# Final RMSNorm statistics: epsilon and the mean factor folded into the accumulator and the reducing matmul, with the last sums and transposes reordered at the kernel's tail

A Trainium2 kernel in Tile, reviewed for correctness before it was run.

## The reference

~~~python
import math
import jax, jax.numpy as jnp
from jax import lax
import numpy as np
D_MODEL = 1024
BATCH = 1
SEQ = 512
DEPTH = 1
DEC_BATCH = 8
DEC_SEQ = 4
PAST_LEN = 4096
PAGE_SIZE = 128
D_RNN = D_MODEL
N_LRU_BLOCKS = 8
LRU_BLOCK = D_RNN // N_LRU_BLOCKS
CONV_LRU = 4
LRU_C = 8.0
N_HEADS = 8
N_KV = 2
HEAD_DIM = D_MODEL // N_HEADS
WINDOW = 128
N_BUCKETS = 32
MAX_EXACT = N_BUCKETS // 2
MAX_DISTANCE = 128
D_FF = 4 * D_MODEL
CONV_FF = 3
EPS = 1e-6
Q_COLS = N_HEADS * HEAD_DIM
KV_COLS = N_KV * HEAD_DIM
IN_COLS = D_RNN + Q_COLS + 2 * KV_COLS + 2 * D_MODEL
kernel_name = "hawk_swa_sink_convffn_step"
def _rmsnorm(x, g):
    x32 = x.astype(jnp.float32)
    y = x32 * lax.rsqrt(jnp.mean(x32 * x32, axis=-1, keepdims=True) + EPS) * g.astype(jnp.float32)
    return y.astype(x.dtype)
def _causal_dwconv(x, prev, w, b):
    width = w.shape[0]
    xx = jnp.concatenate([prev.astype(x.dtype), x], axis=1)
    y = lax.conv_general_dilated(xx, w[:, None, :].astype(x.dtype), window_strides=(1,), padding='VALID',
                                 dimension_numbers=('NWC', 'WIO', 'NWC'), feature_group_count=x.shape[-1])
    return y + b.astype(x.dtype), xx[:, -(width - 1):]
def _rg_lru(x, h0, wr, br, wi, bi, lam, pos0):
    B, T, _ = x.shape
    x32 = x.astype(jnp.float32)
    xb = x32.reshape(B, T, N_LRU_BLOCKS, LRU_BLOCK)
    r = jax.nn.sigmoid(jnp.einsum('btnc,ncd->btnd', xb, wr.astype(jnp.float32)).reshape(B, T, D_RNN) + br.astype(jnp.float32))
    i = jax.nn.sigmoid(jnp.einsum('btnc,ncd->btnd', xb, wi.astype(jnp.float32)).reshape(B, T, D_RNN) + bi.astype(jnp.float32))
    log_a = -LRU_C * r * jax.nn.softplus(-lam.astype(jnp.float32))
    a = jnp.exp(log_a)
    mult = jnp.sqrt(jnp.maximum(-jnp.expm1(2.0 * log_a), 0.0))
    pos = pos0 + jnp.arange(T)
    mult = jnp.where((pos == 0)[None, :, None], 1.0, mult)
    bterm = mult * (i * x32)
    bterm = jnp.concatenate([bterm[:, :1] + a[:, :1] * h0.astype(jnp.float32)[:, None], bterm[:, 1:]], axis=1)
    def combine(left, right):
        a1, b1 = left
        a2, b2 = right
        return a1 * a2, a2 * b1 + b2
    _, h = lax.associative_scan(combine, (a, bterm), axis=1)
    return h.astype(x.dtype), h[:, -1]
def _t5_bucket(d):
    n = jnp.maximum(d, 0)
    nf = jnp.maximum(n, 1).astype(jnp.float32)
    large = MAX_EXACT + (jnp.log(nf / MAX_EXACT) / math.log(MAX_DISTANCE / MAX_EXACT)
                         * (N_BUCKETS - MAX_EXACT)).astype(jnp.int32)
    large = jnp.minimum(large, N_BUCKETS - 1)
    return jnp.where(n < MAX_EXACT, n, large)
def _band_attention(qb, kb, vb, d, valid, sink, rel_bias):
    B, N, Tq, H, HD = qb.shape
    Tk = kb.shape[2]
    G = H // N_KV
    qg = qb.reshape(B, N, Tq, N_KV, G, HD)
    s = jnp.einsum('bnqkgd,bnskd->bnkgqs', qg, kb).astype(jnp.float32) * (HD ** -0.5)
    bias = rel_bias.astype(jnp.float32)[_t5_bucket(d)]
    bias = jnp.transpose(bias, (2, 0, 1)).reshape(N_KV, G, Tq, Tk)
    s = jnp.where(valid[None, :, None, None], s + bias, -jnp.inf)
    sk = sink.astype(jnp.float32).reshape(1, 1, N_KV, G, 1, 1)
    m = jnp.maximum(jnp.max(s, axis=-1, keepdims=True), sk)
    p = jnp.exp(s - m)
    p = p / (jnp.sum(p, axis=-1, keepdims=True) + jnp.exp(sk - m))
    o = jnp.einsum('bnkgqs,bnskd->bnqkgd', p.astype(vb.dtype), vb)
    return o.reshape(B, N * Tq, H * HD)
def _mixer(h, lru_h0, lru_conv_prev, k_cache, v_cache, pos0, w_in, conv_w, conv_b, wr, br, wi, bi, lam,
           w_lru_o, w_attn_o, w_out, sink, rel_bias):
    B, T, _ = h.shape
    proj = h @ w_in
    c0 = D_RNN
    c1 = c0 + Q_COLS
    c2 = c1 + KV_COLS
    c3 = c2 + KV_COLS
    xr, q, k, v, g = jnp.split(proj, [c0, c1, c2, c3], axis=-1)
    g_lru, g_attn = jnp.split(g, 2, axis=-1)
    xc, conv_state = _causal_dwconv(xr, lru_conv_prev, conv_w, conv_b)
    lru_out, h_last = _rg_lru(xc, lru_h0, wr, br, wi, bi, lam, pos0)
    q = q.reshape(B, T, N_HEADS, HEAD_DIM)
    k = k.reshape(B, T, N_KV, HEAD_DIM)
    v = v.reshape(B, T, N_KV, HEAD_DIM)
    if k_cache is None:
        nb = T // WINDOW
        qb = q.reshape(B, nb, WINDOW, N_HEADS, HEAD_DIM)
        def blocks(z):
            zpad = jnp.concatenate([jnp.zeros((B, WINDOW) + z.shape[2:], z.dtype), z], axis=1)
            prev = zpad[:, :T].reshape(B, nb, WINDOW, N_KV, HEAD_DIM)
            cur = z.reshape(B, nb, WINDOW, N_KV, HEAD_DIM)
            return jnp.concatenate([prev, cur], axis=2)
        kb, vb = blocks(k), blocks(v)
        d = (jnp.arange(WINDOW)[:, None] + WINDOW) - jnp.arange(2 * WINDOW)[None, :]
        in_band = (d >= 0) & (d < WINDOW)
        key_exists = (jnp.arange(nb)[:, None, None] > 0) | (jnp.arange(2 * WINDOW)[None, None, :] >= WINDOW)
        valid = in_band[None] & key_exists
        attn = _band_attention(qb, kb, vb, d, valid, sink, rel_bias)
        k_state, v_state = k[:, -WINDOW:], v[:, -WINDOW:]
    else:
        kk = jnp.concatenate([k_cache.astype(k.dtype), k], axis=1)
        vv = jnp.concatenate([v_cache.astype(v.dtype), v], axis=1)
        d = (jnp.arange(T)[:, None] + WINDOW) - jnp.arange(WINDOW + T)[None, :]
        valid = ((d >= 0) & (d < WINDOW))[None]
        attn = _band_attention(q[:, None], kk[:, None], vv[:, None], d, valid, sink, rel_bias)
        k_state, v_state = kk[:, -WINDOW:], vv[:, -WINDOW:]
    merged = jax.nn.sigmoid(g_lru) * (lru_out @ w_lru_o) + jax.nn.sigmoid(g_attn) * (attn @ w_attn_o)
    return merged @ w_out, h_last, conv_state, k_state, v_state
def _conv_ffn(h, prev, w_up, conv_w, conv_b, w_down):
    u = h @ w_up
    u, conv_state = _causal_dwconv(u, prev, conv_w, conv_b)
    val, gate = jnp.split(u, 2, axis=-1)
    return (jax.nn.gelu(gate, approximate=True) * val) @ w_down, conv_state
def _layer(x, lru_h0, lru_conv_prev, k_cache, v_cache, ffn_prev, pos0, l,
           norm_mix_pre, norm_mix_post, norm_ffn_pre, norm_ffn_post, w_in, conv_lru_w, conv_lru_b,
           lru_wr, lru_br, lru_wi, lru_bi, lru_lambda, w_lru_o, w_attn_o, w_out, attn_sink, rel_bias,
           w_up, ffn_conv_w, ffn_conv_b, w_down):
    m, h_last, conv_state, k_state, v_state = _mixer(
        _rmsnorm(x, norm_mix_pre[l]), lru_h0, lru_conv_prev, k_cache, v_cache, pos0,
        w_in[l], conv_lru_w[l], conv_lru_b[l], lru_wr[l], lru_br[l], lru_wi[l], lru_bi[l], lru_lambda[l],
        w_lru_o[l], w_attn_o[l], w_out[l], attn_sink[l], rel_bias)
    x = x + _rmsnorm(m, norm_mix_post[l])
    f, ffn_state = _conv_ffn(_rmsnorm(x, norm_ffn_pre[l]), ffn_prev, w_up[l], ffn_conv_w[l], ffn_conv_b[l], w_down[l])
    x = x + _rmsnorm(f, norm_ffn_post[l])
    return x, h_last, conv_state, k_state, v_state, ffn_state
def setup_inputs(seed: int = 0) -> dict:
    key = jax.random.key(seed)
    ks = jax.random.split(key, 32)
    nrm = lambda k, shape, s: s * jax.random.normal(k, shape, jnp.float32)
    u = jax.random.uniform(ks[20], (DEPTH, D_RNN), jnp.float32, 0.9, 0.999)
    sa = u ** (1.0 / LRU_C)
    return {
        "x_prompt": nrm(ks[0], (BATCH, SEQ, D_MODEL), 1.0),
        "x_sample": nrm(ks[1], (DEC_BATCH, DEC_SEQ, D_MODEL), 1.0),
        "state_lru_h": nrm(ks[2], (DEPTH, DEC_BATCH, D_RNN), 0.5),
        "state_lru_conv": nrm(ks[3], (DEPTH, DEC_BATCH, CONV_LRU - 1, D_RNN), 1.0),
        "cache_win_k": nrm(ks[4], (DEPTH, DEC_BATCH, WINDOW, N_KV, HEAD_DIM), 1.0),
        "cache_win_v": nrm(ks[5], (DEPTH, DEC_BATCH, WINDOW, N_KV, HEAD_DIM), 1.0),
        "state_ffn_conv": nrm(ks[6], (DEPTH, DEC_BATCH, CONV_FF - 1, 2 * D_FF), 1.0),
        "norm_mix_pre": 1.0 + nrm(ks[7], (DEPTH, D_MODEL), 0.05),
        "norm_mix_post": 1.0 + nrm(ks[8], (DEPTH, D_MODEL), 0.05),
        "norm_ffn_pre": 1.0 + nrm(ks[9], (DEPTH, D_MODEL), 0.05),
        "norm_ffn_post": 1.0 + nrm(ks[10], (DEPTH, D_MODEL), 0.05),
        "w_in": nrm(ks[11], (DEPTH, D_MODEL, IN_COLS), D_MODEL ** -0.5),
        "conv_lru_w": nrm(ks[12], (DEPTH, CONV_LRU, D_RNN), CONV_LRU ** -0.5),
        "conv_lru_b": nrm(ks[13], (DEPTH, D_RNN), 0.01),
        "lru_wr": nrm(ks[14], (DEPTH, N_LRU_BLOCKS, LRU_BLOCK, LRU_BLOCK), LRU_BLOCK ** -0.5),
        "lru_br": nrm(ks[15], (DEPTH, D_RNN), 0.1),
        "lru_wi": nrm(ks[16], (DEPTH, N_LRU_BLOCKS, LRU_BLOCK, LRU_BLOCK), LRU_BLOCK ** -0.5),
        "lru_bi": nrm(ks[17], (DEPTH, D_RNN), 0.1),
        "lru_lambda": jnp.log(sa) - jnp.log1p(-sa),
        "w_lru_o": nrm(ks[18], (DEPTH, D_RNN, D_MODEL), D_RNN ** -0.5),
        "w_attn_o": nrm(ks[19], (DEPTH, Q_COLS, D_MODEL), Q_COLS ** -0.5),
        "w_out": nrm(ks[21], (DEPTH, D_MODEL, D_MODEL), D_MODEL ** -0.5),
        "attn_sink": nrm(ks[22], (DEPTH, N_HEADS), 1.0),
        "rel_bias": nrm(ks[23], (N_BUCKETS, N_HEADS), 0.5),
        "w_up": nrm(ks[24], (DEPTH, D_MODEL, 2 * D_FF), D_MODEL ** -0.5),
        "ffn_conv_w": nrm(ks[25], (DEPTH, CONV_FF, 2 * D_FF), CONV_FF ** -0.5),
        "ffn_conv_b": nrm(ks[26], (DEPTH, 2 * D_FF), 0.01),
        "w_down": nrm(ks[27], (DEPTH, D_FF, D_MODEL), D_FF ** -0.5),
    }
def reference(x_prompt, x_sample, state_lru_h, state_lru_conv, cache_win_k, cache_win_v, state_ffn_conv,
              norm_mix_pre, norm_mix_post, norm_ffn_pre, norm_ffn_post, w_in, conv_lru_w, conv_lru_b,
              lru_wr, lru_br, lru_wi, lru_bi, lru_lambda, w_lru_o, w_attn_o, w_out, attn_sink, rel_bias,
              w_up, ffn_conv_w, ffn_conv_b, w_down):
    weights = (norm_mix_pre, norm_mix_post, norm_ffn_pre, norm_ffn_post, w_in, conv_lru_w, conv_lru_b,
               lru_wr, lru_br, lru_wi, lru_bi, lru_lambda, w_lru_o, w_attn_o, w_out, attn_sink, rel_bias,
               w_up, ffn_conv_w, ffn_conv_b, w_down)
    bp = x_prompt.shape[0]
    yp, ys = x_prompt, x_sample
    p_h, p_c, p_k, p_v, p_f = [], [], [], [], []
    s_h, s_c, s_k, s_v, s_f = [], [], [], [], []
    for l in range(DEPTH):
        yp, h1, c1, k1, v1, f1 = _layer(
            yp, jnp.zeros((bp, D_RNN), jnp.float32), jnp.zeros((bp, CONV_LRU - 1, D_RNN), yp.dtype),
            None, None, jnp.zeros((bp, CONV_FF - 1, 2 * D_FF), yp.dtype), 0, l, *weights)
        p_h.append(h1); p_c.append(c1); p_k.append(k1); p_v.append(v1); p_f.append(f1)
        ys, h2, c2, k2, v2, f2 = _layer(
            ys, state_lru_h[l], state_lru_conv[l], cache_win_k[l], cache_win_v[l], state_ffn_conv[l],
            PAST_LEN, l, *weights)
        s_h.append(h2); s_c.append(c2); s_k.append(k2); s_v.append(v2); s_f.append(f2)
    return (yp, ys,
            jnp.stack(p_h), jnp.stack(p_c), jnp.stack(p_k), jnp.stack(p_v), jnp.stack(p_f),
            jnp.stack(s_h), jnp.stack(s_c), jnp.stack(s_k), jnp.stack(s_v), jnp.stack(s_f))
_drawn_inputs = setup_inputs
def setup_inputs(seed=0):
    import zlib
    import numpy as np
    out = dict(_drawn_inputs(seed))
    spreads = {}
    factors = {'ffn_conv_b': 6.958}
    for name, (base, spread) in spreads.items():
        noise = np.random.default_rng([zlib.crc32(name.encode()), seed]).standard_normal(out[name].shape)
        drawn = base * np.exp(spread * noise) if base else spread * noise
        out[name] = __import__('jax').numpy.asarray(drawn.astype(out[name].dtype))
    for name, factor in factors.items():
        out[name] = (out[name] * factor).astype(out[name].dtype)
    return out
~~~

## The kernel before

This version passed the check below.

Parts that the change does not touch are left out, as marked.

~~~python
import math
from contextlib import ExitStack
import numpy as np
import concourse.bass as bass
import concourse.tile as tile
from concourse import mybir
from concourse.masks import make_identity
from concourse._compat import with_exitstack
F32 = mybir.dt.float32
F32R = mybir.dt.float32r
AF = mybir.ActivationFunctionType
ALU = mybir.AluOpType
AX = mybir.AxisListType
P = 128
D = 1024
KD = D // P
SEQ = 512
DB = 8
DT = 4
NS = DB * DT
NT = SEQ + NS
HALF = ((0, 256), (256, NT))
HALF2 = ((0, 272), (272, NT))
HN = 272
BP = SEQ - HN
NH = 8
NKV = 2
HD = 128
WIN = 128
NBK = 32
DFF = 4096
FLAT = SEQ + 7 * DB
FLATU = SEQ + 6 * DB
NEG = -1.0e30
EPS = 1e-6
SCALE = HD ** -0.5
SKEY = 2 * WIN + NKV * NS
S_BUFS = 52
W_BUFS = 12
T_BUFS = 10
RAW_BUFS = 5
SLOT = 568
CH = 4
CHAIN = 10
AHEAD = 4
LOADS = 10
DN_LOADS = 5
APART_S = 30
PLACES = (("a12", "p3", "p1", "a22"), ("a12", "p3", "p1"), ("a12", "p3", "p1"), ("a12",))
E_BUFS = 5
RG_APART = 0
APART = ()
DN_BUFS = 2
SUMS = (4, 3)
NORM_TICKS = (3, 1)
E_AHEAD = {3: 1, 4: 2, 5: 3, 6: 5, 7: 7}
YS = (0.5, 0.5)
HP = 150
NSTART = (1, 0.5)
X1_DVE = (5, 7)
YA = (0.5, 0.5)
YB = (0.5, 0.5)
EARLY = 4
PLAIN = 6
GROUP = (16, 17, 18, 19)
ATTN = (13, 15, 16, 18, 20, 21, 23, 25, 27, 28, 30, 32, 34, 36, 38, 40)
SAMPLE = (38, 42)
GA_TICK = 47
WARM = 6
FILL = 3
KV_TICK = 10
FIRST_LATE = 55
GATES = (55, 57, 59, 61, 73, 74, 75, 76)
EXPS = (64, 64, 65, 66, 79, 79, 80, 81)
SCANS = (67, 68, 69, 71, 82, 83, 84, 85)
GL_TICK = 85
# ... lines 77 to 115 left out
def hawk_step(ctx, tc, I, O):
    nc = tc.nc
    act, dve, pool, pe = nc.scalar, nc.vector, nc.gpsimd, nc.tensor
    keep = ctx.enter_context(tc.tile_pool(name="const", bufs=1))
    sp = ctx.enter_context(tc.tile_pool(name="slots", bufs=S_BUFS))
    wp = ctx.enter_context(tc.tile_pool(name="wsplit", bufs=W_BUFS))
    tp = ctx.enter_context(tc.tile_pool(name="temps", bufs=T_BUFS))
    rp = ctx.enter_context(tc.tile_pool(name="raw", bufs=RAW_BUFS))
    smp = ctx.enter_context(tc.tile_pool(name="small", bufs=4))
    psm = ctx.enter_context(tc.tile_pool(name="psm", bufs=3, space=bass.MemoryType.PSUM))
    psx = ctx.enter_context(tc.tile_pool(name="psx", bufs=5, space=bass.MemoryType.PSUM))
    drp = ctx.enter_context(tc.tile_pool(name="scratch", bufs=1, space=bass.MemoryType.DRAM))
    ctx.enter_context(tc.manual_schedule(engines={pe.engine}))
    mixer = ExitStack()
    cp = mixer.enter_context(tc.tile_pool(name="mixer_const", bufs=1))
    mixer.enter_context(tc.manual_schedule(engines={act.engine, dve.engine, pool.engine}))
    def S(name, dt=F32):
        return sp.tile([P, SLOT], dt, tag="s", name=name)
    def T(name, dt=F32):
        return tp.tile([P, FLAT + 4], dt, tag="t", name=name)
    def RAW(name):
        return rp.tile([P, D], F32, tag="raw", name=name)
    def PM(name):
        return psm.tile([P, 512], F32, tag="mm", name=name)
    def PX(name):
        return psx.tile([P, 512], F32, tag="aux", name=name)
    def SM(name, shape, tag="sm"):
        return smp.tile(shape, F32, tag=tag, name=name)
    def f32(ap):
        return ap.bitcast(F32)
    def mm(out, l, r, start, stop):
        pe.matmul(out, l, r, start=start, stop=stop)
    def sub(out, a, b):
        dve.tensor_tensor(out=out, in0=a, in1=b, op=ALU.subtract)
    def mul(out, a, b):
        dve.tensor_tensor(out=out, in0=a, in1=b, op=ALU.mult)
    def add(out, a, b):
        dve.tensor_tensor(out=out, in0=a, in1=b, op=ALU.add)
    def stt(out, a, s_, b, op0, op1):
        dve.scalar_tensor_tensor(out=out, in0=a, scalar=s_, in1=b, op0=op0, op1=op1)
    side, now, serial, late, last = [], [0], [0], [], []
    def start_at(t, gen):
        serial[0] += 1
        side.append([t, serial[0], gen])
    def sides():
        for e in sorted((e for e in side if e[0] <= now[0]), key=lambda e: e[:2]):
            try:
                e[0] = now[0] + (next(e[2]) or 1)
            except StopIteration:
                side.remove(e)
    def tick(target=0, dt=1):
        now[0] += dt
        todo = late[:]
        late.clear()
        split = [wsplit_hi(u) for u in wclaim(target)]
        first = (sides,) if now[0] < FIRST_LATE else ()
        for f in (*first, *todo, *((sides,) if not first else ())):
            f()
        for u in split:
            wsplit_lo(*u)
        for f in last:
            f()
        last.clear()
    def flush():
        while side or late:
            tick()
    ones = keep.tile([P, P], F32, name="ones")
    pool.memset(ones, 1.0)
    ident = keep.tile([P, P], F32, name="ident")
    make_identity(nc, ident)
    epst = keep.tile([P, 1], F32, name="epst")
    pool.memset(epst, EPS)
    w_in, w_up, w_dn = I["w_in"][0], I["w_up"][0], I["w_down"][0]
    def wsrc(key):
        kind = key[0]
        if kind in ("wr", "wi"):
            return I["lru_" + kind][0, 4 * key[1]:4 * key[1] + 4].rearrange("n c d -> c n d")
        w = {"in": w_in, "lo": I["w_lru_o"][0], "ao": I["w_attn_o"][0], "out": I["w_out"][0]}[kind]
        c = key[-1]
        return w[:, c * P:(c + 1) * P].rearrange("(k p) n -> p k n", p=P)
    qkv_order = (*GROUP, *range(8, 16))
    order = [("in", c) for c in qkv_order]
    mix_order = [*range(28, 36), *range(8)]
    order += [("in", c) for c in mix_order[:15]] + [("wg", 0)] + [("in", c) for c in mix_order[15:]]
    order += [("ao", c) for c in range(8)] + [("wg", 1)]
    order += [("in", 20 + c) for c in range(8)]
    order += [("lo", c) for c in range(8)]
    order += [("out", c) for c in range(8)]
    wpos = {k: i for i, k in enumerate(order)}
    in_slots = {("out", c) for c in range(3, 8)}
    wraw, wunits, wnext = {z: None for z in range(4)}, {}, [8]
    def wname(i):
        return "_".join(str(z) for z in order[i])
    def wload(i):
        key = order[i]
        raw = wraw[i] = rp.tile([P, KD, P], F32, tag="raw", name="raw_" + wname(i))
        if key[0] == "wg":
            for z, nme in enumerate(("lru_wr", "lru_wi")):
                nc.sync.dma_start(out=raw[:, 4 * z:4 * z + 4, :],
                                  in_=I[nme][0, 4 * key[1]:4 * key[1] + 4].rearrange("n c d -> c n d"))
        else:
            nc.sync.dma_start(out=raw, in_=wsrc(key))
    def wclaim(target):
        target = min(target, 2 * len(order))
        for i in range(len(wraw), min(len(order), (target + 1) // 2 + 2)):
            if target:
                wload(i)
# ... lines 223 to 225 left out
    def wsplit_hi(un):
        i, u = un // 2, un % 2
        hl = []
        for x in "hl":
# ... lines 230 to 232 left out
            else:
                t_ = wp.tile([P, 4, P], F32R, tag="w", name=f"w{x}{u}_{wname(i)}")
# ... lines 235 to 242 left out
    def gload(q):
        graw[q] = rp.tile([P, 2, 4 * P], F32, tag="raw", name=f"raw_group{q}")
# ... lines 245 to 248 left out
    def ghigh(q, g, copy):
        hl = []
        for x in "hl":
            nm = f"w{x}{g}_group{q}"
            hl.append(wp.tile([P, 4, P], F32R, tag="w", name=nm) if q < 2 else
# ... lines 254 to 266 left out
    class Full:
        def __init__(self, name, half=HALF):
            self.name, self.half, self.t = name, half, {}
        def alloc(self, k):
            new = S if k or self.name not in APART else (lambda nm, dt: cp.tile([P, SLOT], dt, name=nm))
            self.t[k] = (new(f"{self.name}H{k}", F32R), new(f"{self.name}L{k}", F32R))
            return self.t[k]
        def get(self, k, a, j):
            lo, hi = self.half[a]
            return self.t[k][j][:, lo:hi]
    class Pairs:
        half = HALF2
        def __init__(self, name):
            self.name, self.t = name, {}
        def get(self, k, a, j):
            if (k // 2, a) not in self.t:
                self.t[k // 2, a] = [S(f"{self.name}{x}{k // 2}_{a}", F32R) for x in "HL"]
            return self.t[k // 2, a][j][:, (k % 2) * HN:(k % 2 + 1) * HN]
    def mmhalf(ps, key, X, a, ks=range(KD), js=range(3)):
        n = X.half[a][1] - X.half[a][0]
        for j_ in (js,) if len(js) == 3 else [(j,) for j in js]:
            for k in ks:
                for j, (w, x) in enumerate(((0, 0), (0, 1), (1, 0))):
                    if j in j_:
                        mm(ps[:, :n], wpart(key, k, w), X.get(k, a, x), k == 0 and j == 0, k == KD - 1 and j == 2)
    def step(key, X, a, done, target=None, look=2, quick=False):
        ps = PM("pm" + "_".join(str(z) for z in key) + f"_{a}")
        if quick:
            mmhalf(ps, key, X, a, range(4))
# ... lines 296 to 306 left out
    TOK = [(i * P, P, xp[i * P:(i + 1) * P, :]) for i in range(4)] + [(SEQ, NS, xs)]
    rows_a = cp.tile([32, P], F32, name="rows_a")
    warm = keep.tile([P, 1], F32, name="warm")
    act.dma_start(out=rows_a[0:8, :], in_=I["norm_mix_pre"].rearrange("o (k p) -> (o k) p", p=P))
    act.activation(warm, epst, AF.Sqrt)
    xt = {}
    def xload(i, z):
# ... lines 314 to 321 left out
    relx = cp.tile([NBK + 1, NH], F32, name="relx")
# ... lines 323 to 340 left out
    pv = keep.tile([P, 96], F32, name="pv")
    pw = PX("ps_warm")
    ps0 = PX("ps_rows_a0")
    def warm_up(n):
        for z in range(n):
            mm(pw[:, (z % 4) * P:(z % 4 + 1) * P], ones, ones, True, True)
    warm_up(WARM)
    pe.transpose(ps0[:, 0:8], rows_a[0:8, :], ident[0:8, 0:8])
    G_PRE, G_POST, G_FPRE, G_FPOST, C_W, C_B, C_BR, C_BI, C_LAM = 0, 8, 16, 24, 32, 64, 72, 80, 88
    dve.tensor_copy(pv[:, 0:8], ps0[:, 0:8])
    def newton_rstd(r, v, s_, sq):
        act.activation(s_, sq, AF.Sqrt, scale=1.0 / D, bias=epst)
        dve.tensor_scalar(v, sq, 1.0 / D, EPS, ALU.mult, ALU.add)
        dve.reciprocal(r, s_)
        mul(s_, r, r)
        stt(s_, s_, -0.5, v, ALU.mult, ALU.mult)
        stt(r, s_, 1.5, r, ALU.add, ALU.mult)
    h = Full("h")
    for k in range(KD):
        h.alloc(k)
    sq4 = cp.tile([P, 4, 5], F32, name="sq4")
    dve.memset(sq4[:, 0, :], 1.0)
    dve.memset(sq4[:, 1:4, :], 0.0)
    ss = cp.tile([P, 4, 5], F32, name="ss")
    rsc = cp.tile([P, 4], F32, name="rsc")
    dg_x = T("dg_x")
    rep = cp.tile([P, NT], F32, name="rep")
    xtd = drp.tile([KD, P, NT], F32, name="xtd")
# ... lines 369 to 383 left out
    def hsplit(k, a, ps):
        g = pv[:, G_PRE + k:G_PRE + k + 1]
        act.activation(h.get(k, a, 0), ps, AF.Copy, scale=g)
        stt(h.get(k, a, 1), ps, g, f32(h.get(k, a, 0)), ALU.mult, ALU.subtract)
    kept_x = []
    def xkeep(ks, lo, hi, src, copy):
# ... lines 390 to 403 left out
    def highs(q):
        for z in range(2):
            k = 2 * q + z
            act.activation(h.get(k, 0, 0), pta[q][:, z * 256:(z + 1) * 256], AF.Copy,
                           scale=pv[:, G_PRE + k:G_PRE + k + 1])
    def lows(q):
        for z in range(2):
            k = 2 * q + z
            stt(h.get(k, 0, 1), pta[q][:, z * 256:(z + 1) * 256], pv[:, G_PRE + k:G_PRE + k + 1],
                f32(h.get(k, 0, 0)), ALU.mult, ALU.subtract)
    def keep_a(q):
        xkeep(slice(2 * q, 2 * q + 2), 0, 256, pta[q][:, 0:512], act.copy if q % 2 else dve.tensor_copy)
    ptb = {}
    def keep_b(k):
        xkeep(slice(k, k + 1), 256, NT, ptb.pop(k)[:, :288], act.copy if k % 2 else dve.tensor_copy)
    def trans_b(ks, keep=True):
        for k in ks:
            ps = ptb[k] = PX(f"ps_tb{k}")
            for i in (2, 3, 4):
                pe.transpose(ps[:, (i - 2) * P:(i - 1) * P], xtile(i, k), ident)
            hsplit(k, 1, ps[:, :288])
        if keep:
            keep_bs(ks)
    def keep_bs(ks):
# ... lines 428 to 436 left out
    def row_scales():
        last.append(lambda: xsquares(0))
        yield 3
        for i in (1, 2):
            last.append(lambda i=i: xsquares(i))
            yield
        last.extend(lambda i=i: xsquares(i) for i in (3, 4))
        last.append(roots)
        yield 2
        px = [PX(f"ps_rep{a}") for a in range(2)]
        for a in range(2):
            mm(px[a][:, 0:HN], ones, dg_x[:, a * HN:(a + 1) * HN], True, True)
        for a in range(2):
            act.copy(rep[:, a * HN:(a + 1) * HN], px[a][:, 0:HN])
    rows_b = cp.tile([64, P], F32, name="rows_b")
    fv = keep.tile([P, 256], F32, name="fv")
    rows_f = cp.tile([P, 2, P], F32, name="rows_f")
    cc = cp.tile([P, 8], F32, name="cc")
    cneg = cp.tile([P, 8], F32, name="cneg")
    la = cp.tile([P, 8], F32, name="la")
    lz = cp.tile([P, 8], F32, name="lz")
    lz2 = cp.tile([P, 8], F32, name="lz2")
    st_rows = []
    stT = cp.tile([P, KD, 32], F32, name="stT")
    def params():
# ... lines 462 to 475 left out
        act.activation(la, lam, AF.Abs)
        act.activation(la, la, AF.Exp, scale=-1.0)
        dve.tensor_scalar(lz, la, 2.0, None, ALU.add)
        dve.reciprocal(lz, lz)
# ... lines 480 to 494 left out
    sinkb = cp.tile([P, NH], F32, name="sinkb")
    sink8 = cp.tile([NH, 1], F32, name="sink8")
    hsel = cp.tile([NH, P], F32, name="hsel")
    sinkr = cp.tile([P, 1], F32, name="sinkr")
    lt = cp.tile([P, DB // 2, NH, DT], F32, name="lt")
    rel4 = cp.tile([P, NH], F32, name="rel4")
    biasS = cp.tile([P, 2, SKEY], F32, name="biasS")
    rscr = drp.tile([NH, 3 * WIN], F32, name="rscr")
    rrep = drp.tile([NH, P, 3 * WIN], F32, name="rrep")
# ... lines 504 to 522 left out
    def attn_tables():
        ps = PX("ps_ohp")
        mm(ps[:NH, 0:3 * WIN], relx, ohp, True, True)
        yield
        rvec = T("rvec")[:NH, 0:3 * WIN]
# ... lines 528 to 532 left out
    def sample_tables():
# ... lines 534 to 544 left out
        ps = PX("ps_bs")
        mm(ps[:, 0:SKEY], lt.rearrange("p b h t -> p (b h t)"), ohs, True, True)
        mm(ps[:, 384:385], hsel, sink8, True, True)
        yield
        dve.tensor_copy(sinkr, ps[:, 384:385])
# ... lines 550 to 563 left out
    qs = cp.tile([P, DB, NH, DT], F32, name="qs")
    kn = cp.tile([P, NKV, NS], F32, name="kn")
    vn = cp.tile([P, NKV, NS], F32, name="vn")
    Q, K, V, A = Full("q"), Full("k"), Full("v"), Full("a")
    def split_ps(X, k, a, ps):
        n = HALF[a][1] - HALF[a][0]
        act.activation(X.get(k, a, 0), ps[:, :n], AF.Copy)
        sub(X.get(k, a, 1), ps[:, :n], f32(X.get(k, a, 0)))
    def q_done(hd, a, ps):
# ... lines 573 to 575 left out
        if a == 1:
            mul(qs[:, :, hd, :], ps[:, 256:288].rearrange("p (b t) -> p b t", b=DB),
                rep[:, SEQ:NT].rearrange("p (b t) -> p b t", b=DB))
    kvt = {}
    def k_out(kv, t_):
        px = PX(f"pk{kv}")
        pe.transpose(px[:, 0:P], t_[:, 384:512], ident)
        yield
        ko = SM(f"kout{kv}", [P, P])
        dve.tensor_copy(ko, px[:, 0:P])
        pool.dma_start(out=O["p_win_k"][0, 0, :, kv, :], in_=ko)
        yield
    def kv_done(kv, a, ps, nm, scaled):
        lo, hi = HALF[a]
        if a == 0:
            kvt[nm, kv] = T(f"{nm}{kv}")
        t_ = kvt[nm, kv]
        act.activation(t_[:, lo:hi], ps[:, :hi - lo], AF.Copy)
        if a == 1:
            def scale():
                mul(t_[:, 0:NT], t_[:, 0:NT], rep)
                scaled(kv, t_)
# ... lines 598 to 693 left out
    vnt = cp.tile([NKV * NS, HD], F32, name="vnt")
# ... lines 695 to 776 left out
    stage = cp.tile([P, KD, 36], F32, name="stage")
    L = Full("l", HALF2)
# ... lines 779 to 808 left out
    def gates(c):
# ... lines 810 to 812 left out
        rg[c] = cp.tile([P, SLOT], F32, name=f"rg{c}") if c < RG_APART else S(f"rg{c}")
# ... lines 814 to 863 left out
    def lru_states():
        o_t = rp.tile([36, D], F32, tag="raw", name="lru_rows")
# ... lines 866 to 904 left out
    def first_group():
        accs = [(PX if z == 3 else PM)(f"pm_group{z}") for z in range(4)]
        def prod(q, z, js):
            mmhalf(accs[z], order[z], h, 0, (2 * q, 2 * q + 1), js)
        def splits(q):
# ... lines 910 to 1001 left out
    M = Pairs("m")
# ... lines 1003 to 1016 left out
    mixer.close()
    def stats(acc, nch, nm, more=None):
        ps = PX("pst_" + nm)
        for z in range(nch):
# ... lines 1021 to 1033 left out
    def spread(dg, n, nm):
        rep = PX("rep_" + nm)
        mm(rep[:, :n], ones, dg[:, :n], True, True)
        return rep
    def sq_sum(acc, src, n, first, nm):
        if first:
            act.activation(acc[:, :n], src, AF.Square)
# ... lines 1041 to 1046 left out
    fp = ctx.enter_context(tc.tile_pool(name="ffn", bufs=1))
    pd = ctx.enter_context(tc.tile_pool(name="rawdn", bufs=DN_BUFS))
    trans = ExitStack()
    npool = trans.enter_context(tc.tile_pool(name="norm2", bufs=1))
    parts = {}
    def part_pool(which):
        if not parts:
            trans.close()
            parts["e"] = ctx.enter_context(tc.tile_pool(name="parts", bufs=E_BUFS))
            parts["p"] = ctx.enter_context(tc.tile_pool(name="psums", bufs=2))
        return parts[which]
    def EP(name):
        return part_pool("e").tile([P, HN], F32, tag="e", name=name)
    B = {}
# ... lines 1061 to 1071 left out
    x1d = drp.tile([KD, P, NT], F32, name="x1d")
# ... lines 1073 to 1076 left out
    def norm_chain(a, acc):
# ... lines 1078 to 1124 left out
        with tc.high_priority(offset=HP):
            rep = spread(dg, n, f"f{a}")
            def normed(c, dst):
                stt(dst, x1[c][:, lo:hi], pv[:, G_FPRE + c:G_FPRE + c + 1], rep[:, :n], ALU.mult, ALU.mult)
            def first(k2):
                return h2f[k2][:, 0:2 * HN]
            if a == 0:
# ... lines 1132 to 1145 left out
            for k2 in range(5):
                if k2 < 4:
                    n2[k2] = npool.tile([P, 2 * HN], F32, name=f"h2t{k2}")
# ... lines 1149 to 1159 left out
            for k in range(2):
                sub(first(k), first(k), second(k))
                stt(t2[k], first(k), -1.0, second(2 + k), ALU.mult, ALU.subtract)
                yield 0.5
            for k in range(2):
                add(first(2 + k), first(2 + k), t2[k])
                yield 0.5
            high("t2", lambda k: t2[k])
# ... lines 1168 to 1170 left out
            for k in range(2):
                sub(second(k), second(k), second(2 + k))
                yield 0.5
            for nm, src in (("t3", second), ("t1", first), ("t4", lambda k: first(2 + k))):
                high(nm, src)
                yield 0.5
                low(nm, src)
                yield 0.5
    def out_done(c, acc):
        def f(a, ps):
# ... lines 1181 to 1186 left out
            with tc.high_priority(offset=4 * HP):
                sq_sum(acc, ps[:, :n], n, False, f"wo{a}_{c}")
                act.activation(mt[c][:, lo:hi], ps[:, :n], AF.Copy)
        return f
    QL = 32 // CH - 1
    XOF = {"a11": "b11", "a12": "b21", "p2": "t2", "p3": "t3", "p1": "t1", "p4": "b22", "a22": "t4"}
# ... lines 1193 to 1196 left out
    for p_ in range(EARLY, 32):
# ... lines 1198 to 1203 left out
        for x in todo_:
            plan.append(x)
            ready[p_] = len(plan) + CHAIN + 3
            due += x in places
            while due and halves_ and len(plan) >= ready.get(CH * halves_[0][1] + CH - 1, len(plan) + 1):
                plan.append(halves_.pop(0))
                due -= 1
    plan += halves_
    apart = {x[1] for x, y in zip(plan, plan[1:]) if x[0] == "s" and x[2] == "p1" and y[0] == "s"}
    units = [("e", early[z + y], u) for z in range(0, len(early), 2) for u in range(2) for y in range(2)]
    nearly = len(units)
    units += [x[:3] for x in plan if x[0] == "s" or x[3] == 0] + [("dn", QL, c) for c in range(8)]
    raws, usplit, used = {}, {}, [0, 0, 0, 0]
# ... lines 1217 to 1224 left out
    def load(key, eng=nc.sync):
# ... lines 1226 to 1228 left out
        if key[0] == "dn" and key[1] == QL:
            c = key[2] // 2 * 2
            both = rp.tile([P, CH, 2 * P], F32, tag="raw", name=nm)
# ... lines 1232 to 1234 left out
            return
        if key[2] == "s" and key[1] >= APART_S:
            raws[key] = [S(f"{nm}{z}")[:, 0:512].rearrange("p (k n) -> p k n", k=4) for z in range(2)]
            src = w_up[:, key[1] * P:(key[1] + 1) * P].rearrange("(z k p) n -> z p k n", z=2, p=P)
# ... lines 1239 to 1241 left out
        if key[0] == "dn":
            _, q, c = key
            raws[key] = raw = (S(nm)[:, 0:512].rearrange("p (k n) -> p k n", k=CH) if q == QL - 1 and c > 4 else
                               pd.tile([P, CH, P], F32, tag="d", name=nm))
            src = w_dn[q * CH * P:(q + 1) * CH * P, c * P:(c + 1) * P]
        else:
            raws[key] = raw = rp.tile([P, KD, P], F32, tag="raw", name=nm)
# ... lines 1249 to 1262 left out
    def sums(p_, part):
        w = {nm: source(("s", p_, nm)) for nm in ("p1", "p2", "p4", "a22")}
        if part == 0:
            raws["p3", p_] = part_pool("p").tile([P, 4, P], F32, tag="p", name=f"p3_{p_}")
# ... lines 1267 to 1271 left out
    def do_high(key):
        src, hl = source(key), []
        for x in "hl":
            nm = f"w{x}_" + "_".join(str(z) for z in key)
            if key[0] == "dn" and key[1] == QL or key[0] == "e" and units.index(key) >= W_BUFS // 2:
                t_ = S(nm, F32R)[:, 0:512].rearrange("p (k n) -> p k n", k=4)
            else:
                t_ = wp.tile([P, 4, P], F32R, tag="w", name=nm)
# ... lines 1280 to 1282 left out
    def do_low(key):
        hl, src = usplit[key]
        sub(hl[1], src, f32(hl[0]))
        usplit[key] = hl
    sumq = sorted((i - SUMS[part], key[1], part) for i, key in enumerate(units) for part in range(2)
                  if key[0] == "s" and key[2] == "p2")
    def ahead(n, lag=1):
        def upto_(z, m, f):
            while used[z] < min(m, len(units)):
                f(units[used[z]])
                used[z] += 1
        upto_(3, n + DN_LOADS, lambda key: [load(r) for r in needs(key) if key[0] == "dn"])
        upto_(0, n + LOADS, lambda key: [load(r) for r in needs(key) if key[0] != "dn"])
        while used[2] < min(n, len(units)):
            m = used[2] + 1
            upto_(2, m, do_high)
            upto_(1, m - lag, do_low)
        upto_(1, n - lag, do_low)
        while sumq and sumq[0][0] <= n + 1:
            sums(*sumq.pop(0)[1:])
    at = [0]
# ... lines 1304 to 1306 left out
    sfT = fp.tile([P, KD, 16, 8], F32, name="sfT")
    stage_p = fp.tile([P, KD, 2, 8], F32, name="stage_p")
# ... lines 1309 to 1317 left out
    for a in range(2):
        acc = T(f"acc{a}")
        for c in range(8):
            step(("out", c), M, a, out_done(c, acc), target=upto(("out", c), 1, 3), quick=True)
            if (a, c) == (0, 2):
                sf_rows.append(RAW("sf_rows"))
                nc.sync.dma_start(out=sf_rows[0], in_=I["state_ffn_conv"].rearrange("o b i (m n) -> (o b i m) n", n=D))
            if (a, c) == (0, 6):
                ffn_prev()
            if a == 1 and c >= 3:
                ahead(E_AHEAD[c], 0)
        start_at(now[0] + NSTART[a], norm_chain(a, acc))
    def round_(dt=0.5):
        tick(0, dt)
    def product(ps, ws, nm, start, stop):
        for k in range(4):
            wh, wl = (ws[j][:, k, :] for j in range(2))
            xh, xl = operand(nm, k, 0), operand(nm, k, 1)
            for i, (w, x) in enumerate(((wh, xh), (wh, xl), (wl, xh))):
                pe.matmul(ps[:, :HN], w, x, start=start and k == 0 and i == 0, stop=stop and k == 3 and i == 2,
                          skip_group_check=True)
    ut = {}
    def utile(j):
# ... lines 1341 to 1355 left out
    def tap(j, t):
        u = ut[j]
        if t == 0:
            yt[j] = T(f"uc{j}")
            act.activation(yt[j][:, 0:FLATU], u[:, 0:FLATU], AF.Copy, scale=fv[:, j:j + 1])
        else:
            y = yt[j][:, 0:FLATU]
            stt(y, u[:, t:t + FLATU], fv[:, 64 * t + j:64 * t + j + 1], y, ALU.mult, ALU.add)
    yt, zt = {}, {}
    F = Full("f")
    def glu(p_, stage_):
        yv, yg = yt[p_], yt[32 + p_]
        if stage_ == 0:
            act.activation(yg[:, 0:FLATU], yg[:, 0:FLATU], AF.Gelu_apprx_tanh, bias=fv[:, 224 + p_:225 + p_])
        elif stage_ == 1:
            bv = fv[:, 192 + p_:193 + p_]
            z = zt[p_] = T(f"z{p_}")
            stt(z[:, 0:SEQ], yv[:, 0:SEQ], bv, yg[:, 0:SEQ], ALU.add, ALU.mult)
            vv = [samples(y_)[:, :, 0:4] for y_ in (yv, yg)]
            stt(z[:, SEQ:NT].rearrange("p (b t) -> p b t", b=DB), vv[0], bv, vv[1], ALU.add, ALU.mult)
        elif stage_ == 2:
            act.activation(F.alloc(p_)[0][:, 0:NT], zt[p_][:, 0:NT], AF.Copy)
# ... lines 1378 to 1380 left out
    turn, todo = [0], {}
    def later(k, f, *args):
        todo.setdefault(turn[0] + k, []).append(lambda: f(*args))
    def result(f, *args):
# ... lines 1385 to 1398 left out
    def plain_done(j, a, ps):
# ... lines 1400 to 1414 left out
        for k, f, *args in chain:
            later(k, f, *args)
    def plain(kind, j, u, a):
        if u == 0:
# ... lines 1419 to 1423 left out
    def pair(p_, nm):
        jv, jg = p_, 32 + p_
        ps, e = pst.setdefault(p_, {}), e_.setdefault(p_, {})
        bank = {"a11": "x", "a12": "z", "p2": "x", "p3": "y", "p1": "x", "p4": "w" if p_ in apart else "x",
                "a22": "y"}[nm]
        start = bank not in ps
        if start:
            ps[bank] = PX(f"pu{bank}_{p_}")
        product(ps[bank], usplit["s", p_, nm], XOF[nm], start, nm in ("a12", "p4", "a22") or bank == "x" and nm == "p1" and p_ in apart)
        z = ps[bank][:, :HN]
        def taken(nm_):
            e[nm_] = EP(f"{nm_}_{p_}")
# ... lines 1436 to 1457 left out
        if nm == "a22":
            for k, f, *args in ((1, tap, jv, 0), (2, tap, jv, 1), (2, tap, jg, 0), (3, tap, jv, 2), (4, tap, jg, 1),
                                (5, tap, jg, 2), (6, glu, p_, 0), (7, glu, p_, 1), (8, glu, p_, 2), (9, glu, p_, 3)):
                later(k + 3 if k >= 8 and p_ % CH == CH - 1 and p_ < 31 else k, f, *args)
    ft, xtok = {}, {}
    def down(q, c, a, done, mid=None):
        lo, hi = HALF[a]
        ps = PM(f"pmdn_{q}_{c}_{a}")
        for k in range(CH):
            if k == CH // 2 and mid is not None:
                mid()
            wh, wl = (usplit["dn", q, c][j][:, k, :] for j in range(2))
            xh, xl = (F.get(q * CH + k, a, j) for j in range(2))
            mm(ps[:, :hi - lo], wh, xh, k == 0, False)
            mm(ps[:, :hi - lo], wh, xl, False, False)
            mm(ps[:, :hi - lo], wl, xh, False, k == CH - 1)
        result(done, a, ps)
    def down_done(q, c):
        def f(a, ps):
            lo, hi = HALF[a]
            if q == 0:
                if a == 0:
# ... lines 1480 to 1516 left out
    order_.enter_context(tc.manual_schedule(engines={act.engine, dve.engine}))
    for z in range(0, len(early), 2):
        for u in range(2):
            for j in early[z:z + 2]:
                plain("e", j, u, 0)
                slot(1, int(at[0] + 1 + AHEAD < nearly), nearly)
    at[0], s_ = nearly - AHEAD, 0
    for j in early:
        for u in range(2):
            plain("e", j, u, 1)
            s_ += 1
            slot(s_ <= AHEAD, int(s_ < AHEAD))
    for i, x in enumerate(plan):
        if x[0] == "s":
            pair(*x[1:])
            slot()
        elif x[0] == "q":
            plain(*x)
            slot(x[3])
        else:
            _, q, c, a = x
            down(q, c, a, down_done(q, c))
            slot(a)
        if x == ("s", APART_S - 2, "p3"):
            load(("up", APART_S, "s"), act)
        if x in (("s", 31, "a12"), ("s", 31, "a22")):
            for c in range(0, 4) if x[2] == "a12" else range(4, 8):
                load(("dn", QL, c))
        if i == len(plan) - 8:
            start_at(now[0] + 1, x1_again())
            start_at(now[0] + 3, ffn_states())
    yp, ys = O["y_p"][0], O["y_s"].rearrange("b t d -> (b t) d")
    acc3, sq3 = [T(f"acc3{a}") for a in range(2)], [{}, {}]
    lo1, n1 = HALF[1][0], HALF[1][1] - HALF[1][0]
    def last_done(c):
        def f(a, ps):
            lo, hi = HALF[a]
            n = hi - lo
            f_ = ft[c][:, lo:hi]
            add(f_, f_, ps[:, :n])
            if c >= 2:
                add(acc3[a][:, :n], acc3[a][:, :n], sq3[a][c - 1][:, :n])
            sq3[a][c] = acc3[a] if c == 0 else T(f"sq_ft{a}_{c}")
            act.activation(sq3[a][c][:, :n], f_, AF.Square)
            if c == 0 and n % P:
                pool.memset(sq3[a][c][:, n:n + P - n % P], 0.0)
            if a == 0:
                act.activation(f_, f_, AF.Copy, scale=pv[:, G_FPOST + c:G_FPOST + c + 1])
            elif c == 7:
                add(acc3[1][:, :n], acc3[1][:, :n], sq3[1][7][:, :n])
        return f
    def last_sums(a, nch, ps):
        ts = (acc3[1],) if a else (acc3[0], sq3[0][7])
        for j, t_ in enumerate(ts):
            for z in range(nch):
                mm(ps[:, z:z + 1], t_[:, z * P:(z + 1) * P], ones[:, 0:1], j == 0 and z == 0,
                   j == len(ts) - 1 and z == nch - 1)
        st = SM(f"nst_o{a}", [P, 3, 4], "nst")
        v, r, s_ = (st[:, z, :nch] for z in range(3))
        act.activation(s_, ps[:, :nch], AF.Sqrt, scale=1.0 / D, bias=epst)
        return v, r, s_, ps[:, :nch]
    def last_newton(v, r, s_, sq):
        dve.tensor_scalar(v, sq, 1.0 / D, EPS, ALU.mult, ALU.add)
        dve.reciprocal(r, s_)
        mul(s_, r, r)
        stt(s_, s_, -0.5, v, ALU.mult, ALU.mult)
        stt(r, s_, 1.5, r, ALU.add, ALU.mult)
        return r
    fin = {}
    def b_sums():
        fin["b"] = last_sums(1, 3, PX("pst_o1"))
    def b_scale():
        fin["dg"] = diag(last_newton(*fin["b"]), n1, "o1")
    def b_spread():
        fin["rep"] = spread(fin["dg"], n1, "o1")
    def b_norm(c):
        f_ = ft[c][:, lo1:lo1 + n1]
        stt(f_, f_, pv[:, G_FPOST + c:G_FPOST + c + 1], fin["rep"][:, :n1], ALU.mult, ALU.mult)
        pool.tensor_tensor(out=f_, in0=f_, in1=x1r[c][:, lo1:lo1 + n1], op=ALU.add)
    def rows(i, kk, bank):
        t0, nn, _ = TOK[i]
        px = fin[i, kk] = bank(f"pyo{i}_{kk}")
        for j in range(4):
            pe.transpose(px[:nn, j * P:(j + 1) * P], ft[4 * kk + j][:, t0:t0 + nn], ident)
    def b_out(i, kk, copy=act.copy):
        t0, nn, _ = TOK[i]
        o = S(f"yo{i}_{kk}")[:nn, 0:512]
        copy(o, fin[i, kk][:nn, :])
        if i < 4:
            nc.sync.dma_start(out=yp[t0:t0 + nn, kk * 512:(kk + 1) * 512], in_=o)
        else:
            fin["o", kk] = o
    def a_out(i, kk, r):
        o = xtok[i, kk][:, 0:512]
        if (i, kk) == (1, 1):
            t_ = S("yo_a")[:, 0:512]
            act.activation(t_, fin[i, kk], AF.Copy, scale=r[:, i:i + 1])
            pool.tensor_tensor(out=o, in0=o, in1=t_, op=ALU.add)
        else:
            stt(o, fin[i, kk], r[:, i:i + 1], o, ALU.mult, ALU.add)
        nc.sync.dma_start(out=yp[i * P:(i + 1) * P, kk * 512:kk * 512 + 512], in_=o)
    for a in (1, 0):
        for c in range(8):
            down(QL, c, a, last_done(c), b_sums if (a, c) == (0, 1) else None)
            if a == 0:
                for k, f, *args in {0: ((1, b_scale),),
                                    2: ((0, b_spread), *((1, b_norm, c_) for c_ in range(4))),
                                    4: ((1, b_norm, 4), (1, b_norm, 5)), 5: ((1, b_norm, 6), (1, b_norm, 7),
                                        (0, rows, 2, 0, PX), (0, rows, 3, 0, PX), (1, b_out, 2, 0), (1, b_out, 3, 0))
                                    }.get(c, ()):
                    later(k, f, *args)
            slot()
    for i in (2, 3):
        rows(i, 1, PX)
    while todo:
        slot(0)
    b_out(2, 1, dve.tensor_copy)
    fin["a"] = last_sums(0, 2, PM("pst_o0"))
    b_out(3, 1)
    rows(0, 0, PM)
    r = last_newton(*fin["a"])
    rows(1, 1, PX)
    rows(1, 0, PM)
    a_out(0, 0, r)
    rows(0, 1, PX)
    a_out(1, 0, r)
    a_out(1, 1, r)
    for kk in range(2):
        rows(4, kk, PX)
    for kk in range(2):
        b_out(4, kk)
    a_out(0, 1, r)
    for kk in range(2):
        act.dma_start(out=ys[:, kk * 512:(kk + 1) * 512], in_=fin["o", kk])
    order_.close()
_INS = ["x_prompt", "x_sample", "state_lru_h", "state_lru_conv", "cache_win_k", "cache_win_v", "state_ffn_conv",
        "norm_mix_pre", "norm_mix_post", "norm_ffn_pre", "norm_ffn_post", "w_in", "conv_lru_w", "conv_lru_b",
        "lru_wr", "lru_br", "lru_wi", "lru_bi", "lru_lambda", "w_lru_o", "w_attn_o", "w_out", "attn_sink",
        "rel_bias", "w_up", "ffn_conv_w", "ffn_conv_b", "w_down"]
_OUTS = [("y_p", (1, 512, 1024)), ("y_s", (8, 4, 1024)), ("p_lru_h", (1, 1, 1024)), ("p_lru_conv", (1, 1, 3, 1024)),
         ("p_win_k", (1, 1, 128, 2, 128)), ("p_win_v", (1, 1, 128, 2, 128)), ("p_ffn_conv", (1, 1, 2, 8192)),
         ("s_lru_h", (1, 8, 1024)), ("s_lru_conv", (1, 8, 3, 1024)), ("s_win_k", (1, 8, 128, 2, 128)),
         ("s_win_v", (1, 8, 128, 2, 128)), ("s_ffn_conv", (1, 8, 2, 8192))]
def kernel(**inputs):
    import concourse.bacc as _bacc
    from concourse.bass_utils import run_bass_kernel_spmd as _run
    nc = _bacc.Bacc("TRN2", target_bir_lowering=False, num_devices=1)
    arrays, I, O = {}, {}, {}
    for name in _INS:
        a = np.ascontiguousarray(inputs[name])
        arrays[f"in_{name}_dram"] = a
        I[name] = nc.dram_tensor(f"in_{name}_dram", a.shape, mybir.dt.from_np(a.dtype), kind="ExternalInput").ap()
    for name, a in _shape_constants().items():
        arrays[f"in_{name}_dram"] = a
        I[name] = nc.dram_tensor(f"in_{name}_dram", a.shape, mybir.dt.from_np(a.dtype), kind="ExternalInput").ap()
    for i, (name, shape) in enumerate(_OUTS):
        O[name] = nc.dram_tensor(f"out_{i}_dram", shape, F32, kind="ExternalOutput").ap()
    with tile.TileContext(nc) as tc:
        hawk_step(tc, I, O)
    r = _run(nc, [arrays], core_ids=[0])
    return tuple(r.results[0][f"out_{i}_dram"] for i in range(len(_OUTS)))
~~~

## The change

The tail of the kernel normalises the FFN output, and this version shortens the chain from the last square to the reciprocal root. The reducing matmul now multiplies by a column `mean` of -0.5/D, and epsilon is added into the accumulator during the first accumulation, so PSUM directly holds -0.5·(mean square + eps). The square root then needs only `scale=-2.0`, and the Newton step loses its `tensor_scalar`. For the first half, the accumulations move to an earlier turn, and the final sums are split around the transposes of `rows(3, 1)` so that TensorE has work while the last square is computed.

~~~diff
--- before.py
+++ after.py
@@ -184,8 +184,10 @@
     ident = keep.tile([P, P], F32, name="ident")
     make_identity(nc, ident)
     epst = keep.tile([P, 1], F32, name="epst")
     pool.memset(epst, EPS)
+    mean = keep.tile([P, 1], F32, name="mean")
+    pool.memset(mean, -0.5 / D)
     w_in, w_up, w_dn = I["w_in"][0], I["w_up"][0], I["w_down"][0]
     def wsrc(key):
         kind = key[0]
         if kind in ("wr", "wi"):
@@ -1553,51 +1555,58 @@
             lo, hi = HALF[a]
             n = hi - lo
             f_ = ft[c][:, lo:hi]
             add(f_, f_, ps[:, :n])
-            if c >= 2:
-                add(acc3[a][:, :n], acc3[a][:, :n], sq3[a][c - 1][:, :n])
+            if a and c >= 2:
+                last_acc(a, c - 1)
             sq3[a][c] = acc3[a] if c == 0 else T(f"sq_ft{a}_{c}")
             act.activation(sq3[a][c][:, :n], f_, AF.Square)
             if c == 0 and n % P:
                 pool.memset(sq3[a][c][:, n:n + P - n % P], 0.0)
             if a == 0:
                 act.activation(f_, f_, AF.Copy, scale=pv[:, G_FPOST + c:G_FPOST + c + 1])
             elif c == 7:
-                add(acc3[1][:, :n], acc3[1][:, :n], sq3[1][7][:, :n])
+                last_acc(a, 7)
         return f
-    def last_sums(a, nch, ps):
-        ts = (acc3[1],) if a else (acc3[0], sq3[0][7])
-        for j, t_ in enumerate(ts):
-            for z in range(nch):
-                mm(ps[:, z:z + 1], t_[:, z * P:(z + 1) * P], ones[:, 0:1], j == 0 and z == 0,
-                   j == len(ts) - 1 and z == nch - 1)
-        st = SM(f"nst_o{a}", [P, 3, 4], "nst")
-        v, r, s_ = (st[:, z, :nch] for z in range(3))
-        act.activation(s_, ps[:, :nch], AF.Sqrt, scale=1.0 / D, bias=epst)
-        return v, r, s_, ps[:, :nch]
-    def last_newton(v, r, s_, sq):
-        dve.tensor_scalar(v, sq, 1.0 / D, EPS, ALU.mult, ALU.add)
+    def last_acc(a, c):
+        n = HALF[a][1] - HALF[a][0]
+        if c == 1:
+            stt(acc3[a][:, :n], acc3[a][:, :n], EPS * D / P, sq3[a][c][:, :n], ALU.add, ALU.add)
+        else:
+            add(acc3[a][:, :n], acc3[a][:, :n], sq3[a][c][:, :n])
+    def last_sums(ps, t_, nch, first, last):
+        for z in range(nch):
+            mm(ps[:, z:z + 1], t_[:, z * P:(z + 1) * P], mean, first and z == 0, last and z == nch - 1)
+    def last_root(a, nch, ps):
+        st = SM(f"nst_o{a}", [P, 2, 4], "nst")
+        r, s_ = (st[:, z, :nch] for z in range(2))
+        act.activation(s_, ps[:, :nch], AF.Sqrt, scale=-2.0)
+        return r, s_, ps[:, :nch]
+    def last_newton(r, s_, half):
         dve.reciprocal(r, s_)
         mul(s_, r, r)
-        stt(s_, s_, -0.5, v, ALU.mult, ALU.mult)
+        mul(s_, s_, half)
         stt(r, s_, 1.5, r, ALU.add, ALU.mult)
         return r
     fin = {}
     def b_sums():
-        fin["b"] = last_sums(1, 3, PX("pst_o1"))
+        ps = PX("pst_o1")
+        last_sums(ps, acc3[1], 3, True, True)
+        fin["b"] = last_root(1, 3, ps)
     def b_scale():
         fin["dg"] = diag(last_newton(*fin["b"]), n1, "o1")
     def b_spread():
         fin["rep"] = spread(fin["dg"], n1, "o1")
     def b_norm(c):
         f_ = ft[c][:, lo1:lo1 + n1]
         stt(f_, f_, pv[:, G_FPOST + c:G_FPOST + c + 1], fin["rep"][:, :n1], ALU.mult, ALU.mult)
         pool.tensor_tensor(out=f_, in0=f_, in1=x1r[c][:, lo1:lo1 + n1], op=ALU.add)
-    def rows(i, kk, bank):
+    def rows(i, kk, bank, js=range(4)):
         t0, nn, _ = TOK[i]
-        px = fin[i, kk] = bank(f"pyo{i}_{kk}")
-        for j in range(4):
+        if 0 in js:
+            fin[i, kk] = bank(f"pyo{i}_{kk}")
+        px = fin[i, kk]
+        for j in js:
             pe.transpose(px[:nn, j * P:(j + 1) * P], ft[4 * kk + j][:, t0:t0 + nn], ident)
     def b_out(i, kk, copy=act.copy):
         t0, nn, _ = TOK[i]
         o = S(f"yo{i}_{kk}")[:nn, 0:512]
@@ -1624,15 +1633,21 @@
                                     4: ((1, b_norm, 4), (1, b_norm, 5)), 5: ((1, b_norm, 6), (1, b_norm, 7),
                                         (0, rows, 2, 0, PX), (0, rows, 3, 0, PX), (1, b_out, 2, 0), (1, b_out, 3, 0))
                                     }.get(c, ()):
                     later(k, f, *args)
+                if 1 <= c <= 6:
+                    later(1, last_acc, 0, c)
             slot()
-    for i in (2, 3):
-        rows(i, 1, PX)
+    rows(2, 1, PX)
     while todo:
         slot(0)
+    ps = PM("pst_o0")
+    last_sums(ps, acc3[0], 2, True, False)
+    rows(3, 1, PX, (0, 1))
+    last_sums(ps, sq3[0][7], 2, False, True)
+    fin["a"] = last_root(0, 2, ps)
+    rows(3, 1, PX, (2, 3))
     b_out(2, 1, dve.tensor_copy)
-    fin["a"] = last_sums(0, 2, PM("pst_o0"))
     b_out(3, 1)
     rows(0, 0, PM)
     r = last_newton(*fin["a"])
     rows(1, 1, PX)
~~~

## The check

The check is the build for the chip, then a run in the instruction-level simulator with its race detector on. The run must end, and the outputs must be finite and agree with the reference within bounds. The ways it can end:

A. it passes
B. a data race: two accesses to the same memory (SBUF, PSUM or DRAM) that nothing orders, a PSUM bank conflict among them
C. a semaphore race: a wait that different increments can meet, or an increment or clear that is not ordered with a wait and can change what the wait sees
D. deadlock or hang: instructions wait on each other for ever, whether the build finds the cycle, the simulator stops, or the run times out
E. NaN or inf turns up in an output or on the way
F. wrong values: finite, but they differ from the reference by more than the check allows
G. a read of memory that was never written or still holds another tile's data, or an access out of bounds
H. the build refuses the kernel: no space, an operand or instruction that the hardware rules do not allow, or a check of the builder such as low-precision accumulation
I. the chip stops the program with an error

## The review, before the run

**Algebra on real columns (safe).** `last_acc` at c == 1 adds `EPS * D / P` to each accumulator element. Over 128 partitions that sums to EPS·D, and times -0.5/D it gives -0.5·EPS. PSUM therefore holds -0.5·v with v = mean + eps. `Sqrt` with `scale=-2.0` gives sqrt(v). `mul(s_, s_, half)` gives -0.5·v·r², which is the old Newton term. Both halves run c == 1 exactly once: half 1 through `last_acc(a, c - 1)` at c = 2, half 0 through `later(1, last_acc, 0, c)`.

**Padding columns (least trust).** Half 1 has n = 544 - 256 = 288 columns, and `last_sums(ps, acc3[1], 3, True, True)` reads 3·128 = 384. Columns 288 to 383 are written only by `pool.memset(sq3[a][c][:, n:n + P - n % P], 0.0)`. Epsilon now arrives through `acc3[a][:, :n]`, which stops at column 288.

Column 2 of `pst_o1` is therefore a signed zero on partitions 32 to 127. The old root had `bias=epst`, so these lanes held sqrt(1e-6), and r stayed finite at about 1000. The new call has no bias:
- `Sqrt` of zero is zero.
- `dve.reciprocal(r, s_)` gives infinity.
- `mul(s_, r, r)` is infinity.
- `mul(s_, s_, half)` is infinity times zero, which is NaN.
- `r` ends as NaN.

These lanes are not discarded. `diag(last_newton(*fin["b"]), n1, "o1")` builds the scaled identity, and `spread` contracts all 128 partitions with `mm(rep[:, :n], ones, dg[:, :n], True, True)`. Columns 256 to 287 of `dg` need rows 32 to 127 to be defined. If `diag` multiplies `ident` by `r[:, 2:3]`, as its use suggests, those rows become 0·NaN = NaN. Every replicated scale for the 32 sample tokens is then NaN, and `b_norm` carries it into `ft` and so into all of `y_s`. The body of `diag` is not shown. Restricting it to 32 partitions would need separate zeros below, and infinity would still have appeared in `r`.

**Half 0 (safe).** n = 256, so there is no padding and every lane includes epsilon.

**PSUM group in `pst_o0` (safe).** The first matmul has start; z = 1 and the second pair have no start, and the last one stops. By the Trainium skill's PSUM page, the start clears the written bits of the whole bank, so column 1 overwrites and the second pair accumulates. The transposes between the two pairs go to a separate PX bank. The split `rows` keeps its bank in `fin[i, kk]` and allocates it only when 0 is in `js`.

**Order of accumulation (safe as far as shown).** `later(1, last_acc, 0, c)` is queued after `down` has queued its result, so `sq3[0][c]` should exist first. The value c = 6 is queued for the turn of c = 7, before `while todo` ends. `sq3[0][7]` is summed by the matmul, so no term is lost or counted twice.

**Slots and banks.** The sequence of PX tiles is unchanged. PM still holds `pst_o0`, `pyo0_0` and `pyo1_0` in three buffers. The squares of half 0 live about one turn shorter, within ten T buffers. No cycle is visible: the sums wait on DVE and ScalarE work that is already queued before them.

**Synchronisation.** There are no hand-written semaphores. All accesses go through tiles, so dependencies are tracked.

**Operands.** `mean` is [128, 1] F32 and written at the start; it has the shape of `ones[:, 0:1]`. The `nst` tile shrinks to two rows, and both are written.

Chances: A 6%, B 1%, C 1%, D 2%, E 86%, F 2%, G 1%, H 1%, I 0%.

Forecast: E

## The result

The version produced NaN or inf.

~~~text
NonfiniteError: nst_o1_13432 has 96 nonfinite elements, 25%
~~~

## The repair

A later version passed the same check. Against the failing version:

~~~diff
--- before.py
+++ after.py
@@ -1555,19 +1555,19 @@
             lo, hi = HALF[a]
             n = hi - lo
             f_ = ft[c][:, lo:hi]
             add(f_, f_, ps[:, :n])
             if a and c >= 2:
                 last_acc(a, c - 1)
             sq3[a][c] = acc3[a] if c == 0 else T(f"sq_ft{a}_{c}")
             act.activation(sq3[a][c][:, :n], f_, AF.Square)
             if c == 0 and n % P:
-                pool.memset(sq3[a][c][:, n:n + P - n % P], 0.0)
+                pool.memset(sq3[a][c][:, n:n + P - n % P], EPS * D / P)
             if a == 0:
                 act.activation(f_, f_, AF.Copy, scale=pv[:, G_FPOST + c:G_FPOST + c + 1])
             elif c == 7:
                 last_acc(a, 7)
         return f
     def last_acc(a, c):
         n = HALF[a][1] - HALF[a][0]
         if c == 1:
             stt(acc3[a][:, :n], acc3[a][:, :n], EPS * D / P, sq3[a][c][:, :n], ALU.add, ALU.add)
~~~

## Why

The padding lanes of the second half lost the epsilon they had.

`HALF[1]` covers columns 256 to 543, so n = 288. `last_sums(ps, acc3[1], 3, True, True)` multiplies three blocks of 128 columns, 384 in all. Columns 288 to 383 of `acc3[1]` are written only by `pool.memset(sq3[a][c][:, n:n + P - n % P], 0.0)`. In column 2 of `pst_o1`, these padding columns become partitions 32 to 127, which is 96 lanes.

Before the change, the root was taken with `bias=epst`. Those lanes then gave sqrt(1e-6), a reciprocal near 1000 and a finite Newton result. The bias protected the padding as well as the data.

The change moves epsilon into `stt(acc3[a][:, :n], acc3[a][:, :n], EPS * D / P, sq3[a][c][:, :n], ALU.add, ALU.add)`. That instruction stops at column n. The root becomes `act.activation(s_, ps[:, :nch], AF.Sqrt, scale=-2.0)` with no bias. In order, for each of the 96 lanes:

- The matmul against `mean` sums 128 products of zero and gives a zero of either sign.
- `Sqrt` with `scale=-2.0` gives zero.
- `dve.reciprocal(r, s_)` gives an infinity.

The message fits these numbers. 96 elements at 25% means a block of 384, which is 128 partitions by the 3 columns of the `[:, z, :nch]` views in `nst_o1`. The whole `nst` tile has 128 × 8 = 1024 elements, so the figure belongs to one view. The reciprocal is the first instruction in code order that can write a non-finite value there. Its 96 infinities match the count. The message names the tile, not the instruction, so the reciprocal is inferred from the code.

The repair changes one value: the memset now writes `EPS * D / P` instead of 0.0. That is 1e-6 · 1024 / 128 = 8e-6 per element. Over 128 partitions times -0.5/1024 the sum is -5e-7, exactly the -0.5·eps that a real column with zero data would carry. The root is then 1e-3 and the reciprocal 1000. The Newton step gives r² · (-5e-7) = -0.5, and (-0.5 + 1.5) · 1000 = 1000. This is the value the old code produced in those lanes.

The repair removes the cause and does not merely silence the check, because every lane the root reads now includes epsilon. The memset range starts at column n and `last_acc` writes only `[:, :n]`, so epsilon enters each column once. For half 0, n % P is 0 and the memset does not run, so that half is unaffected. No other line differs. The reordered `rows`, the split sums in `pst_o0` and the queued `last_acc` calls stayed as they were in the version that passed.

The evidence does not settle how far the infinity would have travelled. The later steps include infinity times zero in `mul(s_, s_, half)`, which is NaN, and then `diag`, whose body is left out. Whether `y_s` would have received NaN depends on that body.

## On a chip

Nothing shown ran this on a chip. The code feeds the same zeros to `Sqrt`, and its result to `reciprocal`, there, so non-finite scales in those 96 lanes are likely, but the skill pages do not state what either engine returns for zero. If `diag` scales `ident` by r, the product of `ones` with `dg` would then be expected to spread NaN to the 32 sample tokens, and the skill pages name no check on the chip that would object.

## The review in hindsight

The forecast was right, and the review placed the fault on the lanes that the tool then counted. The deciding step was to compare the width that is read with the width that receives epsilon: "Epsilon now arrives through `acc3[a][:, :n]`, which stops at column 288", against 384 columns read. From this it named column 2, partitions 32 to 127, which is the 96 of the message.

It followed the chain through `reciprocal` to the first infinity. It also said that infinity would appear in `r` whatever `diag` does, so the left-out body of `diag` did not weaken the forecast. Its statements that half 0, the `pst_o0` group and the accumulation order are sound agree with the repaired version, which keeps those lines and passes. No real flaw stands out.

## What to carry to other kernels

When an additive guard such as epsilon moves from a late instruction to an earlier one, compare the ranges that the two cover. A bias on the root reaches every lane read, padding included, while an add on `[:, :n]` does not. Find the value with which each padded lane is filled and carry it through the root and the reciprocal. Choose a fill that keeps the padding finite, as the passing repair does with `EPS * D / P`, and check that no sum over real data takes that fill in.
